# A change to a kernel

A Trainium2 kernel in raw Bass. Each change is traced through the code before it is run; then its result is given, and at the end why.

## The inputs

From the reference program:

~~~python
D_MODEL = 1024
BATCH = 1
SEQ = 256
DEPTH = 2
N_META = 16
D_MIX = D_MODEL
POOL_WIDTH = D_MIX // 4
POOL_WINDOWS = (2, 4, 8, 16)
POOL_GROUP = POOL_WIDTH // len(POOL_WINDOWS)
CONV_WIDTH = D_MIX // 4
CONV_K = 3
GLA_WIDTH = D_MIX // 2
GLA_HEADS = 4
GLA_DV = GLA_WIDTH // GLA_HEADS
GLA_DK = GLA_DV // 2
GLA_KW = GLA_HEADS * GLA_DK
GLA_GATE_RANK = 16
GLA_TAU = 16.0
GLA_CHUNK = 64
D_FF = 2816
FFN_RESID = 0.5
EPS = 1e-6
PROJ_SIZES = (POOL_WIDTH, CONV_WIDTH, CONV_WIDTH, CONV_WIDTH, GLA_KW, GLA_KW, GLA_WIDTH, GLA_GATE_RANK, GLA_WIDTH)
D_PROJ = sum(PROJ_SIZES)
kernel_name = 'hymba_pool_conv_gla_macaron_block'
_drawn_inputs = setup_inputs
def setup_inputs(seed: int = 0) -> dict:
    key = jax.random.key(seed)
    ks = jax.random.split(key, 22)
    f32 = jnp.float32
    nrm = lambda k, shape, s: jax.random.normal(k, shape, f32) * s
    gain = lambda k, shape: 1.0 + 0.02 * jax.random.normal(k, shape, f32)
    return {
        'x': nrm(ks[0], (BATCH, SEQ, D_MODEL), 1.0),
        'meta': nrm(ks[1], (N_META, D_MODEL), 1.0),
        'ffn1_pre': gain(ks[2], (DEPTH, D_MODEL)),
        'ffn1_post': gain(ks[3], (DEPTH, D_MODEL)),
        'ffn1_wg': nrm(ks[4], (DEPTH, D_MODEL, D_FF), D_MODEL ** -0.5),
        'ffn1_wu': nrm(ks[5], (DEPTH, D_MODEL, D_FF), D_MODEL ** -0.5),
        'ffn1_wd': nrm(ks[6], (DEPTH, D_FF, D_MODEL), D_FF ** -0.5),
        'mix_pre': gain(ks[7], (DEPTH, D_MODEL)),
        'mix_post': gain(ks[8], (DEPTH, D_MODEL)),
        'w_in': nrm(ks[9], (DEPTH, D_MODEL, D_PROJ), D_MODEL ** -0.5),
        'pool_w': nrm(ks[10], (DEPTH, len(POOL_WINDOWS), POOL_GROUP, POOL_GROUP), POOL_GROUP ** -0.5),
        'pool_scale': gain(ks[11], (DEPTH, POOL_WIDTH)),
        'conv_w': nrm(ks[12], (DEPTH, CONV_K, CONV_WIDTH), CONV_K ** -0.5),
        'gla_w2': nrm(ks[13], (DEPTH, GLA_GATE_RANK, GLA_KW), GLA_GATE_RANK ** -0.5),
        'gla_b2': nrm(ks[14], (DEPTH, GLA_KW), 0.01),
        'gla_norm': gain(ks[15], (DEPTH, GLA_WIDTH)),
        'w_out': nrm(ks[16], (DEPTH, D_MIX, D_MODEL), D_MIX ** -0.5),
        'ffn2_pre': gain(ks[17], (DEPTH, D_MODEL)),
        'ffn2_post': gain(ks[18], (DEPTH, D_MODEL)),
        'ffn2_wg': nrm(ks[19], (DEPTH, D_MODEL, D_FF), D_MODEL ** -0.5),
        'ffn2_wu': nrm(ks[20], (DEPTH, D_MODEL, D_FF), D_MODEL ** -0.5),
        'ffn2_wd': nrm(ks[21], (DEPTH, D_FF, D_MODEL), D_FF ** -0.5),
    }
def setup_inputs(seed=0):
    import zlib
    import numpy as np
    out = dict(_drawn_inputs(seed))
    spreads = {}
    factors = {'ffn1_post': 3.232,
     'mix_post': 2.691,
     'pool_scale': 12.181,
     'gla_b2': 8.0,
     'gla_norm': 13.593,
     'ffn2_pre': 4.072,
     'ffn2_post': 16.417}
    for name, (base, spread) in spreads.items():
        noise = np.random.default_rng([zlib.crc32(name.encode()), seed]).standard_normal(out[name].shape)
        drawn = base * np.exp(spread * noise) if base else spread * noise
        out[name] = __import__('jax').numpy.asarray(drawn.astype(out[name].dtype))
    for name, factor in factors.items():
        out[name] = (out[name] * factor).astype(out[name].dtype)
    return out
~~~

## The kernel

This version passes the check below. Parts that the changes do not touch are left out, as marked.

~~~python
from contextlib import ExitStack
import numpy as np
import concourse.bass as bass
from concourse import mybir
ALU = mybir.AluOpType
ACT = mybir.ActivationFunctionType
F32 = mybir.dt.float32
F32R = mybir.dt.float32r
I32 = mybir.dt.int32
U32 = mybir.dt.uint32
P = 128
NMETA = 16
D = 1024
KT = D // P
FF = 2816
FT = FF // P
GROUPS = FT // 2
HEADS = 4
EPS = 1e-6
RING = 4
UNIT = 2048
DOWN_K = (6, 6, 5, 5)
# ... lines 23 to 29 stand in the diff
OUT = {name: n + 1 for n, name in enumerate(("q", "k", "pool", "cb", "cc", "cu", "g0", "g1"))}
EVACS = len(OUT)
POOL_WINDOWS = (2, 4, 8, 16)
BASE = 4
LEVELS = (8, 16, 32)
MASKED = 1 + len(LEVELS)
TAILED = 3
# ... lines 37 to 51 left out
def trunk(nc, x, meta, ffn1_pre, ffn1_post, ffn1_wg, ffn1_wu, ffn1_wd, mix_pre, mix_post, w_in,
# ... lines 53 to 55 left out
    T = SEQ + NMETA
    DEPTH = w_in.shape[0]
# ... lines 58 to 60 left out
    u0 = 0
    for layer in range(DEPTH):
        for kind in ("ffn1", "mix", "ffn2"):
            last = layer == DEPTH - 1
            phases.append(dict(
                kind=kind, layer=layer, u0=u0, b=len(phases),
                f=2 * layer + (kind == "ffn2"),
                m=layer,
                t_in=NMETA if last and kind == "ffn2" else 0,
                t_out=NMETA if last and kind != "ffn1" else 0))
            u0 += MIX_UNITS if kind == "mix" else FFN_UNITS
# ... lines 72 to 77 left out
    with ctx:
        def sb(name, shape, dt=F32):
            return ctx.enter_context(nc.sbuf_tensor(name, shape, dt))
        def sem(name):
            return ctx.enter_context(nc.semaphore(name))
        h = sb("h", [P, KT, T])
        x_hi = sb("x_hi", [P, KT, T], F32R)
# ... lines 85 to 87 left out
        raw = sb("raw", [P, RING, UNIT])
        w_hi = sb("w_hi", [P, RING, UNIT], F32R)
        w_lo = sb("w_lo", [P, RING, UNIT], F32R)
        cst = sb("cst", [P, P + 2 * T + MASKED * 32])
        w_glow = sb("w_glow", [P, DEPTH * KT, NMETA])
        r_tok = sb("r_tok", [P, 3])
        ones = sb("ones", [P, T])
        par = sb("par", [P, P])
# ... lines 96 to 98 left out
        w2 = sb("w2", [NMETA, DEPTH, 256])
        wp = sb("wp", [P, DEPTH, 2, P])
        ident = cst[:, 0:P]
        inv_count = cst[:, P:P + 2 * T].rearrange("p (a t) -> p a t", a=2)
        sq_odd = sb("sq_odd", [P, 2, T])
        mean4 = sb("mean4", [P, T // 4])
        root4 = sb("root4", [P, T // 4])
        def mask(n, rows, cols):
            at = P + 2 * T + n * 32
            return cst[0:rows, at:at + cols].bitcast(U32)
# ... lines 109 to 115 left out
        def place(name, shape, dt=F32):
            n = 4 * int(np.prod(shape[1:]))
            t = nc.alloc_sbuf_tensor_at(name, shape, dt, offset=arena_at + laid[0])
            laid[0] += n
            assert laid[0] <= arena_bytes, (name, laid[0], arena_bytes)
            return t
        hid_hi = place("hid_hi", [P, FT, T], F32R)
        hid_lo = place("hid_lo", [P, FT, T], F32R)
        gate = place("gate", [P, 2, 2, T])
        up = place("up", [P, 2, 2, T])
        laid[0] = 0
        x_tok = place("x_tok", [P, 2, D])
        meta_tok = place("meta_tok", [NMETA, D])
        par_rows = place("par_rows", [P, P])
        out_tok = place("out_tok", [P, 2, D])
        laid[0] = 0
        q = place("q", [P, 2, T])
        k = place("k", [P, 2, T])
        v = place("v", [P, 4, T])
        b = place("b", [P, 2, T])
        la = place("la", [P, 2, T])
        lt = place("lt", [P, 2, T])
        dec = place("dec", [P, 2, 2, T])
        qd = place("qd", [P, 2, 2, T])
        kd = place("kd", [P, 2, 2, T])
        v_tok = place("v_tok", [P, 3, 512])
        s_all = place("s_all", [P, 2, HEADS, T])
        s_c = place("s_c", [P, 2, 4, 32])
        s_last = place("s_last", [TAIL, 2, 2, TAIL])
        g_out = place("g_out", [P, 4, T])
        c_cu = place("c_cu", [P, 2, T])
        yq_hi = place("yq_hi", [P, 4, T], F32R)
        yq_lo = place("yq_lo", [P, 4, T], F32R)
        mid = place("mid", [P, 2, T // BASE])
        z_pad = place("z_pad", [P, 2, 2 + T])
        glow = z_pad[0:NMETA, 0, 2:2 + T]
        y_tmp = sq_odd
# ... lines 153 to 161 left out
        ps = ctx.enter_context(nc.psum_tensor("ps", [P, 8, 512], F32))
        raw_in = [sem(f"raw_in{i}") for i in range(RING)]
        unit_hi = sem("unit_hi")
        unit_lo = sem("unit_lo")
        unit_used = sem("unit_used")
        ident_in = sem("ident_in")
        gain_in = sem("gain_in")
        par_in = sem("par_in")
# ... lines 170 to 175 stand in the diff
        zeroed = sem("zeroed")
        ones_set = sem("ones_set")
        ends_tr = sem("ends_tr")
        staged = [sem(f"staged{i}") for i in range(4)]
        par_ready = sem("par_ready")
        h_ready = sem("h_ready")
        xh_ready = sem("xh_ready")
# ... lines 183 to 199 left out
        hid_lo_ready = sem("hid_lo_ready")
# ... lines 201 to 235 left out
        glow_in = sem("glow_in")
        glow_ready = sem("glow_ready")
# ... lines 238 to 244 left out
        C = {}
        rows = [("ffn1_pre", ffn1_pre, KT), ("ffn1_post", ffn1_post, KT), ("mix_pre", mix_pre, KT),
# ... lines 247 to 249 left out
        n_rows = 0
        for name, _, per in rows:
            C[name] = (n_rows, per)
            n_rows += DEPTH * per
        n_first = DEPTH * rows[0][2]
        def col(name, layer, i):
            base, per = C[name]
            c = base + layer * per + i
            return par[:, c:c + 1]
        def load_rows(eng, name, src, per, landed):
            r0 = C[name][0]
# ... lines 261 to 264 left out
            eng.dma_start(par_rows[r0:r0 + DEPTH * per, :], by_tile).then_inc(landed, 16)
# ... lines 266 to 269 left out
        def squares(blk, pair):
            if phases[blk]["kind"] == "mix":
                return sq_odd if pair % 2 else sq_even
            return sq_all[:, 2 * pair:2 * pair + 2]
        def spread(ph_t0, n):
            w = (T - ph_t0) // 4
            src = ps[:, 4:8, 0:w]
            return src if n == 1 else src.unsqueeze(1).to_broadcast([P, n, 4, w])
        def last_of(ph, what):
            return ph["u0"] + what + 1 + RING
        UP_UNITS = 2 * GROUPS
        def job_bank(j):
            return 4 + 2 * (j % 2)
        @block.sync
        def _(sp):
            def load(slot, value, *copies):
                sp.wait_ge(unit_lo, value)
                for dst, src in copies:
                    sp.dma_start(dst, src).then_inc(raw_in[slot], 16)
# ... lines 289 to 295 stand in the diff
                        sp.dma_start(x_tok[:, tt, cols], x[0, tt * P:(tt + 1) * P, cols]).then_inc(x_in[half], 16)
                    if half:
                        sp.dma_start(dst[:, 0, ks], wg[:, ks, 0:256]).then_inc(raw_in[0], 16)
                    sp.dma_start(dst[:, 1, ks], wu[:, ks, 0:256]).then_inc(raw_in[0] if half else first_in, 16)
            def other_rows():
                for name, src, per in rows[1:]:
                    load_rows(sp, name, src, per, par_in)
            def constant_loads():
                sp.dma_start(cst[:, P:], consts[:, P:]).then_inc(masks_in, 16)
                sp.dma_start(w2[:, :, :], gla_w2.rearrange("l r n -> r l n")).then_inc(mix_in, 16)
                for l in range(DEPTH):
                    sp.dma_start(w_glow[:, l * KT:(l + 1) * KT, :],
                                 w_in[l].rearrange("(k p) n -> p k n", p=P)[:, :, C_GLOW:C_GLOW + NMETA])\
                      .then_inc(glow_in, 16)
                sp.wait_ge(zeroed, 1)
                for g in range(2):
                    sp.dma_start(wp[g * 64:g * 64 + 64, :, :, g * 64:g * 64 + 64].rearrange("c l a d -> c (l a) d"),
                                 pool_w.rearrange("l (a g) c d -> g c (l a) d", g=2)[g]).then_inc(mix_in, 16)
            for ph in phases:
                u0, layer = ph["u0"], ph["layer"]
                if ph["kind"] != "mix":
                    wg, wu, wd = weights(ph)
                    def up_unit(j, value, cols):
                        slot = (u0 + j) % RING
                        dst = raw[:, slot].rearrange("p (s k n) -> p s k n", s=2, k=4)
                        ks = slice(4 * (j % 2), 4 * (j % 2) + 4)
                        load(slot, value, (dst[:, 0], wg[:, ks, cols]), (dst[:, 1], wu[:, ks, cols]))
                    for j in range(2):
                        if j == 0 and u0 == 0:
# ... lines 325 to 336 stand in the diff
                            slot = (u0 + UP_UNITS + j) % RING
                            dst = raw[:, slot, 0:nk * 256].rearrange("p (k n) -> p k n", k=nk)
                            cols = bass.ds(i * 256, 256)
                            load(slot, i * 4 + (u0 + UP_UNITS + j + 1),
                                 (dst[:, 0:3], wd[:, k0:k0 + 3, cols]), (dst[:, 3:nk], wd[:, k0 + 3:k0 + nk, cols]))
                            k0 += nk
                else:
                    wi = w_in[layer].rearrange("(k p) n -> p k n", p=P)
                    wo = w_out[layer].rearrange("(k p) n -> p k n", p=P)
                    def block_unit(j, w, k0, nk, c0, n):
                        slot = (u0 + j) % RING
                        dst = raw[:, slot, 0:nk * n].rearrange("p (k n) -> p k n", k=nk)
                        half = nk // 2
                        load(slot, u0 + j + 1, (dst[:, 0:half], w[:, k0:k0 + half, c0:c0 + n]),
                             (dst[:, half:nk], w[:, k0 + half:k0 + nk, c0:c0 + n]))
                    block_unit(0, wi, 0, 4, C_QK, 512)
                    block_unit(1, wi, 4, 4, C_QK, 512)
                    for j, (_, c0) in enumerate(PROJ):
                        block_unit(2 + j, wi, 0, 8, c0, 256)
                    for j in range(4):
                        block_unit(10 + j, wo, 4 * (j % 2), 4, 512 * (j // 2), 512)
            for n, (half, tt) in enumerate(((0, 0), (0, 1), (1, 0), (1, 1))):
                cols = slice(half * 512, half * 512 + 512)
                sp.wait_ge(staged[n], 1)
                sp.dma_start(out[0, tt * P:(tt + 1) * P, cols], out_tok[:, tt, cols]).then_inc(done_out, 16)
            sp.wait_ge(done_out, 64)
        @block.scalar
        def _(act):
# ... lines 365 to 369 left out
            load_rows(act, *rows[0], gain_in)
# ... lines 371 to 374 left out
            def high(slot, n, arrived, free):
                act.wait_ge(raw_in[slot], arrived)
                act.wait_ge(unit_used, free)
                act.activation(w_hi[:, slot, 0:n], raw[:, slot, 0:n], ACT.Copy).then_inc(unit_hi, 1)
            def high_unit(u, n):
                high(u % RING, n, 32 * (u // RING + 1), u + 1)
            def split_h(bnd, gain, layer, t0):
                for kk in range(KT):
                    act.wait_ge(h_ready, 8 * bnd + kk + 1)
                    act.activation(x_hi[:, kk, t0:T], h[:, kk, t0:T], ACT.Copy,
                                   scale=col(gain, layer, kk)).then_inc(xh_ready, 1)
                    act.activation(f[:, kk, t0:T], h[:, kk, t0:T], ACT.Square).then_inc(sq_ready, 1)
            def pair_evac(blk, pair, bank, t0, sem_, count):
                src = ps[:, bank:bank + 2, 0:T - t0]
                mix = phases[blk]["kind"] == "mix"
                if pair < 3:
                    act.wait_ge(sem_, count)
                    if pair == 2 and mix:
                        act.wait_ge(sq_used, 2 * phases[blk]["m"] + 1)
                    dst = squares(blk, pair)
                    act.activation(dst[:, :, t0:T], src, ACT.Square).then_inc(sq_pair, 1)
                    act.activation(f[:, 2 * pair:2 * pair + 2, t0:T], src, ACT.Copy).then_inc(pair_out, 1)
# ... lines 397 to 404 left out
            def high_x(kk):
                act.wait_ge(h_ready, kk + 1)
                act.activation(x_hi[:, kk, :], h[:, kk, :], ACT.Copy, scale=col("ffn1_pre", 0, kk)).then_inc(xh_ready, 1)
            def first_high(half):
                tiles = lambda w: w[:, 0].rearrange("p (s n) -> p s n", s=2)[:, :, 512 * half:512 * half + 512]
                if half:
                    act.wait_ge(raw_in[0], 32)
                else:
                    act.wait_ge(first_in, 32)
# ... lines 414 to 440 stand in the diff
                    fi = ph["f"]
                    def group(parity, ua, i4, i32, idx, dst, first=False):
                        high(ua % RING, UNIT, i32 + 32 * (ua // RING + 1), i4 + (ua + 1))
                        if first:
                            load_table(ACT.Silu)
                        act.wait_ge(gate_ready, idx)
                        act.activation(gate[:, parity, :, t0:T], gate[:, parity, :, t0:T], ACT.Silu)\
                           .then_inc(silu_done, 1)
                        high((ua + 1) % RING, UNIT, i32 + 32 * ((ua + 1) // RING + 1), i4 + (ua + 2))
                        act.wait_ge(hid_mul, idx)
                        act.activation(dst, up[:, parity, :, t0:T], ACT.Copy).then_inc(hid_hi_ready, 1)
                    group(0, u0 + RING, 0, 0, GROUPS * fi + 1, hid_hi[:, 0:2, t0:T], first=True)
                    with act.Fori(0, GROUPS // 2) as i:
                        for g in (1, 2):
                            group(g % 2, u0 + 2 * g + RING, i * 4, i * 32, i * 2 + (GROUPS * fi + g + 1),
                                  hid_hi[:, bass.ds(i * 4 + 2 * g, 2), t0:T])
                    d0 = u0 + UP_UNITS
                    for pair in range(KT // 2):
                        last_pair = pair == KT // 2 - 1
                        if last_pair:
                            load_table(ACT.Sqrt)
                        for j in range(4):
                            u = d0 + 4 * pair + j + RING
                            if not last_pair:
                                high_unit(u, DOWN_K[j] * 256)
                            elif j < 3 and bnd < NB - 1:
                                high_unit(u, UNIT)
                        pair_evac(bnd, pair, 4 + 2 * (pair % 2), t0, unit_used, last_of(ph, UP_UNITS + 4 * pair + 3))
                else:
                    m, t1 = ph["m"], ph["t_out"]
                    def ahead(j):
                        high_unit(u0 + j, UNIT)
# ... lines 473 to 521 left out
                    act.activation(r_tok[:, 0:2].unsqueeze(2),
# ... lines 523 to 570 left out
                    for a in range(4):
                        act.wait_ge(y_ready, 6 * m + a + 3)
                        high_y(x_hi[:, 4 + a, :], y_head[:, a, :])
# ... lines 574 to 577 left out
                    for pair in range(2):
                        pair_evac(bnd, pair, 2 * pair, t1, unit_used, last_of(ph, 11))
# ... lines 580 to 587 left out
            for n, bank in enumerate((0, 2, 1)):
                act.wait_ge(ends_tr, 2 + KT + n + 1)
# ... lines 590 to 592 left out
        def _(v_):
            own = [0]
            def mark(ins):
                ins.then_inc(dve, 1)
                own[0] += 1
                return own[0]
            def low(slot, n, count):
                v_.wait_ge(unit_hi, count)
                v_.tensor_tensor(w_lo[:, slot, 0:n], raw[:, slot, 0:n], f32(w_hi[:, slot, 0:n]), ALU.subtract)\
                  .then_inc(unit_lo, 1)
            def low_unit(u, n):
                low(u % RING, n, u + 1)
            def tok(r, a, t0):
                return r[:, t0:T].unsqueeze(1).to_broadcast([P, a, T - t0])
            def new_h(bnd, post, pre, layer, layer_pre, t0, final):
                def low_x(kk):
                    v_.wait_ge(xh_ready, 8 * bnd + kk + 1)
                    v_.scalar_tensor_tensor(x_lo[:, kk, t0:T], h[:, kk, t0:T], col(pre, layer_pre, kk),
                                            f32(x_hi[:, kk, t0:T]), ALU.mult, ALU.subtract).then_inc(xl_ready, 1)
                c = {}
                def scale(kk, n):
# ... lines 614 to 616 left out
                    c[kk] = c[kk + n - 1] = mark(v_.tensor_tensor(fq, fq, spread(t0, n), ALU.mult))
                def add(kk):
                    v_.wait_ge(dve, c[kk])
                    v_.scalar_tensor_tensor(h[:, kk, t0:T], f[:, kk, t0:T], col(post, layer, kk),
                                            h[:, kk, t0:T], ALU.mult, ALU.add).then_inc(h_ready, 1)
# ... lines 622 to 628 left out
                if not final:
# ... lines 630 to 632 left out
                    if phases[bnd]["kind"] == "mix":
# ... lines 634 to 636 left out
                        for j in range(4):
                            rows_ = slice(32 * j, 32 * j + NMETA)
                            last = v_.tensor_tensor(glow[:, j * w4:(j + 1) * w4], ps[rows_, 5, 0:w4], root4[rows_, 0:w4],
                                                    ALU.mult)
                        last.then_inc(glow_out, 1)
            def invert(root, count, done, t0):
                w4 = (T - t0) // 4
                v_.wait_ge(root, count)
# ... lines 645 to 651 stand in the diff
                    last = v_.tensor_scalar(par[:, cs], par[:, cs], 0.5, None, ALU.mult)
                c = mark(last)
                v_.wait_ge(dve, c)
                v_.sem_inc(par_ready, 1)
            v_.memset(ones[:, :], 1.0).then_inc(ones_set, 1)
            v_.memset(eps[:, :], EPS).then_inc(eps_set, 1)
            for _ in range(RING):
                v_.sem_inc(unit_lo, 1)
            v_.sem_inc(up_evac, 1)
            v_.sem_inc(up_evac, 1)
            def first_low(half):
                tiles = lambda w: w[:, 0].rearrange("p (s n) -> p s n", s=2)[:, :, 512 * half:512 * half + 512]
                if half:
                    v_.wait_ge(unit_hi, 1)
                else:
                    v_.wait_ge(first_hi, 1)
                v_.tensor_tensor(tiles(w_lo), tiles(raw), f32(tiles(w_hi)), ALU.subtract)\
                  .then_inc(unit_lo if half else first_lo, 1)
            v_.wait_ge(ends_tr, 1)
            v_.tensor_copy(par[:, 0:n_first], ps[:, 7, T:T + n_first]).then_inc(par_ready, 1)
            def low_x(kk):
# ... lines 673 to 692 stand in the diff
                u0, layer, bnd, t0 = ph["u0"], ph["layer"], ph["b"], ph["t_in"]
                low_unit(u0 + 3, UNIT)
                if ph["kind"] != "mix":
                    fi = ph["f"]
                    def group(parity, ua, i4, idx, first=False):
                        low(ua % RING, UNIT, i4 + (ua + 1))
                        if first:
# ... lines 700 to 703 left out
                        v_.tensor_tensor(gate[:, parity, :, t0:T], ps[:, bank:bank + 2, 0:T - t0],
                                         tok(r_pre, 2, t0), ALU.mult).then_inc(gate_ready, 1)
                        v_.tensor_tensor(up[:, parity, :, t0:T], ps[:, bank + 2:bank + 4, 0:T - t0],
                                         tok(r_pre, 2, t0), ALU.mult).then_inc(up_evac, 1)
                        low((ua + 1) % RING, UNIT, i4 + (ua + 2))
                    group(0, u0 + RING, 0, GROUPS * fi + 1, first=True)
                    with v_.Fori(0, GROUPS // 2) as i:
# ... lines 711 to 722 stand in the diff
                            u = d0 + 4 * pair + j + RING
                            if not last_pair:
# ... lines 725 to 730 stand in the diff
                    def ahead(j):
                        low_unit(u0 + j, UNIT)
                    def by_block(x_, bs, n):
                        return x_[:, :, 0:n].rearrange("p a (n s) -> p a n s", s=bs)
                    def exponents(j):
                        if j >= 2:
                            v_.wait_ge(q_dec, JOBS * m + j - 1)
                            v_.wait_ge(k_dec, JOBS * m + j - 1)
                        d = dec[:, j % 2]
                        if j == 0:
                            bb = by_block(b, BASE, T)
                            c = mark(v_.tensor_tensor(mid[:, :, :], bb[:, :, :, 0], bb[:, :, :, BASE - 1], ALU.add))
                            v_.wait_ge(dve, c)
                            ref = mid[:, :, :].unsqueeze(3).to_broadcast([P, 2, T // BASE, BASE])
                            v_.scalar_tensor_tensor(by_block(d, BASE, T), ref, -0.5, bb, ALU.mult, ALU.add)\
                              .then_inc(dec_arg, 1)
                        elif j < JOBS - 1:
# ... lines 748 to 750 left out
                            ref = bb[:, :, :, hf - 1:hf].to_broadcast([P, 2, n // bs, hf])
# ... lines 752 to 754 left out
                        else:
                            ref = b[:, :, 2 * P - 1:2 * P]
                            v_.tensor_tensor(d[:, :, 0:2 * P], ref.to_broadcast([P, 2, 2 * P]), b[:, :, 0:2 * P],
                                             ALU.subtract)
                            v_.tensor_tensor(d[:, :, 2 * P:T], b[:, :, 2 * P:T], ref.to_broadcast([P, 2, TAIL]),
# ... lines 760 to 768 left out
                    def k_decay(j):
# ... lines 770 to 774 left out
                        v_.tensor_tensor(keys(kd[:, j % 2]), keys(k), keys(d), ALU.mult).then_inc(k_dec, 1)
                    def take_scores(j):
# ... lines 777 to 781 left out
                        last = v_.copy_predicated(
                            s_c[:, :, :, :], mask(j, P, 32).unsqueeze(1).unsqueeze(1).to_broadcast([P, 2, 4, 32]), src)
                        if j < TAILED:
                            last = v_.copy_predicated(
                                s_last[:, :, :, :],
                                mask(j, TAIL, TAIL).unsqueeze(1).unsqueeze(1).to_broadcast([TAIL, 2, 2, TAIL]),
                                ps[0:TAIL, bank:bank + 2, P:P + 2 * TAIL].rearrange("p r (a t) -> p r a t", a=2))
                        last.then_inc(cp_out, 1)
                    def low_y(n, kk, src):
                        v_.wait_ge(y_hi, 8 * m + n)
                        hi, lo = (yq_hi, yq_lo) if kk < 4 else (x_hi, x_lo)
                        v_.tensor_tensor(lo[:, kk, :], src, f32(hi[:, kk, :]), ALU.subtract).then_inc(y_lo, 1)
                    def out_of_psum(name, dst, bank, used, by=r_pre):
                        v_.wait_ge(unit_used, last_of(ph, used))
                        v_.tensor_tensor(dst, ps[:, bank:bank + 2, 0:T], tok(by, 2, 0), ALU.mult).then_inc(m_evac, 1)
# ... lines 797 to 802 left out
                    v_.scalar_tensor_tensor(q[:, :, :], ps[:, 0:2, 0:T], 0.125, tok(r_pre, 2, 0), ALU.mult, ALU.mult)\
# ... lines 804 to 807 left out
                    c = mark(v_.scalar_tensor_tensor(flat(la), flat(la), 0.0, flat(lt), ALU.min, ALU.subtract))
                    v_.wait_ge(dve, c)
                    for a in range(2):
                        c = mark(v_.tensor_tensor_scan(b[:, a, :], ones[:, 0:T], la[:, a, :], 0.0, ALU.mult, ALU.add))
# ... lines 812 to 844 left out
                    for a in range(2):
                        v_.wait_ge(y_hi, 8 * m + a + 1)
                        v_.scalar_tensor_tensor(yq_lo[:, a, :], ps[:, 2 + a, 0:T], col("pool_scale", layer, a),
                                                f32(yq_hi[:, a, :]), ALU.mult, ALU.subtract).then_inc(y_lo, 1)
                    v_.wait_ge(m_evac, EVACS * m + OUT["cc"])
                    v_.wait_ge(unit_used, last_of(ph, 7))
                    v_.tensor_tensor(z_pad[:, :, 2:2 + T], ps[:, 0:2, 0:T], c_cu[:, :, :], ALU.mult).then_inc(m_evac, 1)
# ... lines 852 to 861 left out
                    for a in range(2):
                        v_.wait_ge(dve, c - 1 + a)
                        v_.tensor_tensor(c_cu[:, a, :], c_cu[:, a, :], c_b[:, a, :], ALU.mult).then_inc(y_ready, 1)
# ... lines 865 to 882 left out
                    for a in range(4):
                        v_.tensor_tensor(y_head[:, a, :], y_head[:, a, :], ps[:, 4 + a, 0:T], ALU.mult).then_inc(y_ready, 1)
# ... lines 885 to 897 left out
            v_.wait_ge(ends_tr, 2 + KT + 4)
            v_.tensor_copy(out_tok[:, 1, 512:1024], ps[:, 3, :]).then_inc(staged[3], 1)
        @block.gpsimd
        def _(pool):
# ... lines 902 to 904 left out
            for ph in phases:
                bnd, t0 = ph["b"], ph["t_in"]
                if ph["kind"] != "mix":
                    fi = ph["f"]
                    def group(parity, idx, dst_hi, dst_lo):
                        pool.wait_ge(silu_done, idx)
                        pool.wait_ge(up_evac, idx + 2)
                        pool.tensor_tensor(up[:, parity, :, t0:T], gate[:, parity, :, t0:T],
                                           up[:, parity, :, t0:T], ALU.mult).then_inc(hid_mul, 1)
# ... lines 914 to 921 left out
                else:
# ... lines 923 to 969 left out
                    own(pool.tensor_tensor(y_tmp[lo_, 1, :], win_a[lo_, 1, now], inv_count[lo_, 1], ALU.mult))
                    own(pool.tensor_tensor(win_b[hi_, 1, now], win_a[hi_, 1, now], win_a[hi_, 1, back(8)], ALU.add))
                    own(pool.tensor_tensor(y_tmp[hi_, 1, :], win_b[hi_, 1, now], inv_count[hi_, 1], ALU.mult))
# ... lines 973 to 978 left out
        def _(pe):
# ... lines 980 to 983 left out
            def unit(slot, count, view, k_list, m_list, bank, xs, t0, k_first, k_last, high=None, low=None,
                     m_sets=None, after=None, before_last=None, at=-1, between=None):
                pe.wait_ge(unit_lo, count)
                xh, xl = xs
                m_sets = m_sets or [m_list]
                def low_part(kk, kg, ms_):
                    pe.wait_ge(*low(kg))
                    for mm in ms_:
                        last = pe.matmul(ps[:, bank + mm, 0:T - t0], view(w_hi, kk, mm), xl[:, kg, t0:T],
                                         start=False, stop=kg == k_last)
                    return last
                for n, ms_ in enumerate(m_sets):
                    for kk, kg in enumerate(k_list):
                        if before_last and n == len(m_sets) - 1 and kk == at % len(k_list):
                            before_last()
                        outs = [ps[:, bank + mm, 0:T - t0] for mm in ms_]
                        if high:
                            pe.wait_ge(*high(kg))
                        for o, mm in zip(outs, ms_):
                            if not high:
                                last = mm3(o, view(w_hi, kk, mm), view(w_lo, kk, mm), xh[:, kg, t0:T], xl[:, kg, t0:T],
                                           kg == k_first, kg == k_last)
                            else:
                                pe.matmul(o, view(w_hi, kk, mm), xh[:, kg, t0:T], start=kg == k_first, stop=False)
                                pe.matmul(o, view(w_lo, kk, mm), xh[:, kg, t0:T], start=False, stop=False)
                        if high and kk:
                            low_part(kk - 1, kg - 1, ms_)
                    if high:
                        last = low_part(kk, kg, ms_)
                    if after and n < len(m_sets) - 1 and after[n] is not None:
# ... lines 1014 to 1017 left out
            def up_view(slot):
                def view(w, kk, mm):
                    tiles = w[:, slot].rearrange("p (s k n) -> p s k n", s=2, k=4)
                    return tiles[:, mm // 2, kk, (mm % 2) * P:(mm % 2 + 1) * P]
                return view
            def k_view(slot, nk, n):
                def view(w, kk, mm):
                    return w[:, slot, 0:nk * n].rearrange("p (k n) -> p k n", k=nk)[:, kk, mm * P:(mm + 1) * P]
                return view
# ... lines 1027 to 1038 left out
            def sum_pair(blk, t0, pair):
                pe.wait_ge(sq_pair, 5 * blk + pair + 1)
                mix = phases[blk]["kind"] == "mix"
                if pair == 0 and mix:
                    pe.wait_ge(pair_out, 4 * blk + 2)
                for n in range(2):
                    last = add_tile(3, squares(blk, pair)[:, n], t0, pair == 0 and n == 0, False)
                if pair < 2 and mix:
# ... lines 1047 to 1052 left out
            def opening(ph, view_of, t0):
                u0, bnd = ph["u0"], ph["b"]
# ... lines 1055 to 1066 left out
                def with_low(j):
                    view = view_of((u0 + j) % RING)
                    for kk in range(4):
                        kg = 4 * j + kk
                        if ph["kind"] == "mix" and kg == 2:
                            spread_pre()
                        if ph["kind"] == "mix" and kg == 5:
                            decay_gate()
                        pe.wait_ge(xl_ready, 8 * bnd + kg + 1)
                        for mm in range(4):
# ... lines 1077 to 1105 stand in the diff
                last.then_inc(ss_pre, 1)
                if ph["kind"] == "mix":
                    pe.wait_ge(glow_ready, 1)
                    w4 = T // 4
                    for kk in range(KT):
                        for j in range(4):
                            last = pe.matmul(ps[32 * j:32 * j + NMETA, 5, 0:w4], w_glow[:, ph["layer"] * KT + kk, :],
                                             h[:, kk, j * w4:(j + 1) * w4], start=kk == 0, stop=kk == KT - 1)
                    last.then_inc(glow_mm, 1)
                if bnd:
                    with_low(0)
                    if ph["kind"] != "mix":
                        spread_pre()
                    with_low(1)
                else:
                    with_low(1)
                    spread_pre()
            def stay_warm(bank, products):
                for _ in range(products):
                    pe.matmul(ps[:, bank, 0:T], ones[:, 0:P], ones[:, :], start=True, stop=True)
            for _ in range(RING):
                pe.sem_inc(unit_used, 1)
            pe.wait_ge(ones_set, 1)
            stay_warm(0, WARM_START)
            pe.wait_ge(ident_in, 16)
# ... lines 1131 to 1148 stand in the diff
                xs = (x_hi, x_lo)
                if ph["kind"] != "mix":
                    fi = ph["f"]
                    def group(parity, ja, i4, idx):
                        pe.wait_ge(up_evac, idx)
                        for j in range(2):
                            u = u0 + ja + j
                            unit(u % RING, i4 + (u + 1 + RING), up_view(u % RING), range(4 * j, 4 * j + 4), range(4),
                                 4 * parity, xs, t0, 0, KT - 1)
# ... lines 1158 to 1165 stand in the diff
                    d0 = u0 + UP_UNITS
                    hid = (hid_hi, hid_lo)
                    pe.wait_ge(up_evac, GROUPS * fi + GROUPS + 1)
# ... lines 1169 to 1174 stand in the diff
                        for j, nk in enumerate(DOWN_K):
                            u = d0 + 4 * pair + j
                            kw = {}
                            if pair == 0:
                                kw = dict(high=hid_tile, low=hid_tile)
                            if pair == 3 and j == 3:
                                def all_sums():
# ... lines 1182 to 1185 left out
                            unit(u % RING, u + 1 + RING, k_view(u % RING, nk, 256), range(k0, k0 + nk), range(2),
                                 4 + 2 * (pair % 2), hid, t0, 0, FT - 1, **kw)
                            k0 += nk
                    sum_tile(bnd, t0, 1)
                    t_end = t0
                else:
# ... lines 1192 to 1194 left out
                    def part(name, bank, k0, k1):
                        u = u0 + 2 + names.index(name)
                        view = k_view(u % RING, 8, 256)
                        if k0 == 0:
                            pe.wait_ge(unit_lo, u + 1 + RING)
                        for kk in range(k0, k1):
                            for mm in range(2):
                                last = mm3(ps[:, bank + mm, 0:T], view(w_hi, kk, mm), view(w_lo, kk, mm), x_hi[:, kk, :],
# ... lines 1203 to 1211 left out
                    def job(j):
# ... lines 1213 to 1215 left out
                        def score(s0, rows, r, at, a, s, t):
                            h_ = slice(64 * r, 64 * r + 64)
                            n = t.stop - t.start
                            return pe.matmul(ps[s0:s0 + rows, bank + r, at:at + n], kd[h_, j % 2, a, s], qd[h_, j % 2, a, t],
# ... lines 1220 to 1251 left out
                    for hh in range(HEADS):
                        for ch in range(2):
                            pe.transpose(ps[:, ch, hh * P:(hh + 1) * P], v[:, hh, ch * P:(ch + 1) * P], ident)
                        pe.matmul(ps[0:TAIL, 6, hh * P:(hh + 1) * P], v[:, hh, 2 * P:T], ident, start=True, stop=True)
                    for ch in range(2):
                        pe.transpose(ps[:, 7, ch * P:(ch + 1) * P], r_pre[:, ch * P:(ch + 1) * P], ident)
                    pe.matmul(ps[0:TAIL, 7, 2 * P:3 * P], r_pre[:, 2 * P:T], ident, start=True, stop=True)\
# ... lines 1259 to 1320 left out
                    y_waits = dict(high=lambda kg: (y_hi, 8 * m + kg + 1), low=lambda kg: (y_lo, 8 * m + kg + 1))
# ... lines 1322 to 1335 left out
            for half in range(2):
                for tt in range(2):
                    for kk in range(4 * half, 4 * half + 4):
                        pe.wait_ge(h_ready, 8 * NB + kk + 1)
                        last = pe.transpose(ps[:, 2 * tt + half, (kk % 4) * P:(kk % 4 + 1) * P],
                                            h[:, kk, NMETA + tt * P:NMETA + (tt + 1) * P], ident)
                    last.then_inc(ends_tr, 1)
# ... lines 1343 to 1357 left out
~~~

## The check

Each version is built for the chip and then run in the instruction-level simulator with its race detector on. The run must end, and the outputs must be finite and agree with the reference within bounds. A version can fail by a data race, a semaphore race, a deadlock, NaN or inf, wrong values, a read of memory that it has not written, or a refusal by the build. The simulator fills memory that was never written with NaN and refuses most reads of bytes that still belong to an earlier tile.

## Change 1, to the kernel above

~~~diff
--- before.py
+++ after.py
@@ -23,7 +23,7 @@
 LOG_DECAY_MIN = -50.0
 MIX_UNITS = 14
 TAU = 16.0
-WARM_START, WARM_BOUNDARY = 6, 3
+WARM_START, WARM_BOUNDARY = 4, 3
 C_QK = 1024
 C_GLOW = 2048
 PROJ = (("v0", 1536), ("v1", 1792), ("pool", 0), ("cb", 256), ("cc", 512), ("cu", 768), ("g0", 2064), ("g1", 2320))
@@ -170,6 +170,7 @@
         masks_in = sem("masks_in")
         mix_in = sem("mix_in")
         x_in = [sem(f"x_in{i}") for i in range(2)]
+        meta_in = sem("meta_in")
         first_in = sem("first_in")
         first_hi = sem("first_hi")
         first_lo = sem("first_lo")
@@ -289,7 +290,7 @@
             def first_unit():
                 wg, wu, _ = weights(phases[0])
                 dst = raw[:, 0].rearrange("p (s k n) -> p s k n", s=2, k=4)
-                sp.dma_start(meta_tok[:, :], meta).then_inc(x_in[0], 16)
+                sp.dma_start(meta_tok[:, :], meta).then_inc(meta_in, 16)
                 for half in range(2):
                     cols, ks = slice(half * 512, half * 512 + 512), slice(2 * half, 2 * half + 2)
                     for tt in range(2):
@@ -325,12 +326,12 @@
                             first_unit()
                         else:
                             up_unit(j, u0 + j + 1, slice(0, 256))
-                        if j == 1 and u0 == 0:
-                            other_rows()
-                            constant_loads()
                     with sp.Fori(0, GROUPS // 2) as i:
                         for j in range(4):
                             up_unit(2 + j, i * 4 + (u0 + 2 + j + 1), bass.ds(i * 512 + 256 + 256 * (j // 2), 256))
+                    if u0 == 0:
+                        other_rows()
+                        constant_loads()
                     with sp.Fori(0, KT // 2) as i:
                         k0 = 0
                         for j, nk in enumerate(DOWN_K):
@@ -414,27 +415,30 @@
                 act.activation(tiles(w_hi), tiles(raw), ACT.Copy).then_inc(unit_hi if half else first_hi, 1)
             first_high(0)
             act.wait_ge(par_ready, 1)
-            for kk in range(4):
-                high_x(kk)
+            high_x(0)
+            high_x(1)
             first_high(1)
+            high_x(2)
+            high_x(3)
+            high_unit(1, UNIT)
             for kk in range(4, KT):
                 high_x(kk)
-            high_unit(1, UNIT)
             for kk in range(KT):
                 act.activation(f[:, kk, :], h[:, kk, :], ACT.Square).then_inc(sq_ready, 1)
+            high_unit(2, UNIT)
             act.wait_ge(eps_set, 1)
             load_table(ACT.Sqrt)
+            high_unit(3, UNIT)
             for ph in phases:
                 u0, layer, bnd, t0 = ph["u0"], ph["layer"], ph["b"], ph["t_in"]
                 if bnd:
                     split_h(bnd, {"ffn1": "ffn1_pre", "mix": "mix_pre", "ffn2": "ffn2_pre"}[ph["kind"]], layer, t0)
-                else:
-                    high_unit(u0 + 2, UNIT)
                 w4 = (T - t0) // 4
                 act.wait_ge(ss_pre, bnd + 1)
                 act.activation(mean4[:, 0:w4], ps[:, 4, 0:w4], ACT.Sqrt, bias=eps[:, :],
                                scale=1.0 / D).then_inc(pre_root, 1)
-                high_unit(u0 + 3, UNIT)
+                if bnd:
+                    high_unit(u0 + 3, UNIT)
                 act.wait_ge(pre_bc, bnd + 1)
                 act.activation(quarters(r_pre, t0), spread(t0, 1), ACT.Copy).then_inc(r_pre_out, 1)
                 if ph["kind"] != "mix":
@@ -645,7 +649,7 @@
                 v_.reciprocal(root4[:, 0:w4], mean4[:, 0:w4]).then_inc(done, 1)
             def other_parameters():
                 v_.wait_ge(ends_tr, 1 + KT + 1)
-                c = mark(v_.tensor_copy(par[:, n_first:n_rows], ps[:, 6, T + n_first:T + n_rows]))
+                c = mark(v_.tensor_copy(par[:, n_first:n_rows], ps[:, 2, n_first:n_rows]))
                 v_.wait_ge(dve, c)
                 for name in ("ffn1_post", "ffn2_post"):
                     cs = slice(C[name][0], C[name][0] + DEPTH * KT)
@@ -673,20 +677,24 @@
                 v_.wait_ge(xh_ready, kk + 1)
                 v_.scalar_tensor_tensor(x_lo[:, kk, :], h[:, kk, :], col("ffn1_pre", 0, kk),
                                         f32(x_hi[:, kk, :]), ALU.mult, ALU.subtract).then_inc(xl_ready, 1)
-            for kk in range(KT):
+            def first_h(kk):
                 v_.wait_ge(ends_tr, kk + 2)
                 v_.tensor_copy(h[:, kk, :], ps[:, kk, 0:T]).then_inc(h_ready, 1)
-                if kk == 3:
-                    first_low(0)
+            first_h(0)
+            first_h(1)
+            first_low(0)
+            first_h(2)
+            first_h(3)
             first_low(1)
             for kk in range(4):
                 low_x(kk)
+            for kk in range(4, KT):
+                first_h(kk)
             low_unit(1, UNIT)
             for kk in range(4, KT):
                 low_x(kk)
-            other_parameters()
+            low_unit(2, UNIT)
             invert(pre_root, 1, pre_inv, 0)
-            low_unit(2, UNIT)
             POST = {"ffn1": "ffn1_post", "mix": "mix_post", "ffn2": "ffn2_post"}
             PRE = {"ffn1": "ffn1_pre", "mix": "mix_pre", "ffn2": "ffn2_pre"}
             for ph in phases:
@@ -711,12 +719,6 @@
                         for g in (1, 2):
                             group(g % 2, u0 + 2 * g + RING, i * 4, i * 2 + (GROUPS * fi + g + 1))
                     d0 = u0 + UP_UNITS
-                    if bnd == 0:
-                        v_.wait_ge(glow_in, 16 * DEPTH)
-                        c0 = C["mix_pre"][0]
-                        v_.tensor_tensor(w_glow[:, :, :], w_glow[:, :, :],
-                                         par[:, c0:c0 + DEPTH * KT].unsqueeze(2).to_broadcast([P, DEPTH * KT, NMETA]),
-                                         ALU.mult).then_inc(glow_ready, 1)
                     for pair in range(KT // 2):
                         last_pair = pair == KT // 2 - 1
                         for j in range(4):
@@ -725,6 +727,13 @@
                                 low_unit(u, DOWN_K[j] * 256)
                             elif j < 3 and bnd < NB - 1:
                                 low_unit(u, UNIT)
+                        if bnd == 0 and pair == 1:
+                            other_parameters()
+                            v_.wait_ge(glow_in, 16 * DEPTH)
+                            c0 = C["mix_pre"][0]
+                            v_.tensor_tensor(w_glow[:, :, :], w_glow[:, :, :],
+                                             par[:, c0:c0 + DEPTH * KT].unsqueeze(2).to_broadcast([P, DEPTH * KT, NMETA]),
+                                             ALU.mult).then_inc(glow_ready, 1)
                     t_end = t0
                 else:
                     m, t_end = ph["m"], ph["t_out"]
@@ -1077,29 +1086,42 @@
                             last = pe.matmul(ps[:, mm, 0:T - t0], view(w_hi, kk, mm), x_lo[:, kg, t0:T],
                                              start=False, stop=kg == KT - 1)
                     last.then_inc(unit_used, 1)
-                for j in range(2):
+                def first_units():
+                    def products(w, j, k_list):
+                        view = view_of(j)
+                        for kk in k_list:
+                            kg = 4 * j + kk
+                            pe.wait_ge(xh_ready, kg + 1)
+                            for mm in range(4):
+                                pe.matmul(ps[:, mm, 0:T], view(w, kk, mm), x_hi[:, kg, :],
+                                          start=kg == 0 and w is w_hi, stop=False)
+                    pe.wait_ge(first_hi, 1)
+                    products(w_hi, 0, (0, 1))
+                    first_tiles(4)
+                    pe.wait_ge(first_lo, 1)
+                    products(w_lo, 0, (0, 1))
+                    pe.wait_ge(unit_hi, 1)
+                    products(w_hi, 0, (2, 3))
+                    pe.wait_ge(unit_lo, 1 + RING)
+                    products(w_lo, 0, (2, 3))
+                    with_low(0)
+                    pe.wait_ge(unit_hi, 2)
+                    products(w_hi, 1, range(4))
+                    pe.wait_ge(unit_lo, 2 + RING)
+                    products(w_lo, 1, range(4))
+                if bnd == 0:
+                    first_units()
+                for j in range(2 if bnd else 0):
                     slot = (u0 + j) % RING
                     view = view_of(slot)
-                    if bnd or j:
-                        pe.wait_ge(unit_lo, u0 + j + 1 + RING)
+                    pe.wait_ge(unit_lo, u0 + j + 1 + RING)
                     for kk in range(4):
                         kg = 4 * j + kk
-                        if bnd == 0 and kg == 0:
-                            pe.wait_ge(first_lo, 1)
-                        if bnd == 0 and kg == 2:
-                            pe.wait_ge(unit_lo, 1 + RING)
                         pe.wait_ge(xh_ready, 8 * bnd + kg + 1)
                         for mm in range(4):
                             o = ps[:, mm, 0:T - t0]
                             pe.matmul(o, view(w_hi, kk, mm), x_hi[:, kg, t0:T], start=kg == 0, stop=False)
                             pe.matmul(o, view(w_lo, kk, mm), x_hi[:, kg, t0:T], start=False, stop=False)
-                    if bnd == 0 and j == 0:
-                        with_low(0)
-                if bnd == 0:
-                    pe.wait_ge(par_in, 16 * (len(rows) - 1))
-                    pe.wait_ge(h_ready, KT)
-                    pe.transpose(ps[:, 6, T:T + n_rows], par_rows[0:n_rows, :], ident[0:n_rows, 0:n_rows])\
-                      .then_inc(ends_tr, 1)
                 pe.wait_ge(sq_ready, 8 * bnd + 8)
                 for kk in range(KT):
                     last = add_tile(4, f[:, kk], t0, kk == 0, kk == KT - 1)
@@ -1131,18 +1153,19 @@
             pe.wait_ge(gain_in, 16)
             pe.transpose(ps[:, 7, T:T + n_first], par_rows[0:n_first, :], ident[0:n_first, 0:n_first])\
               .then_inc(ends_tr, 1)
+            pe.wait_ge(meta_in, 16)
             for kk in range(KT):
-                if kk == 0:
-                    pe.wait_ge(x_in[0], 48)
-                if kk == 4:
-                    pe.wait_ge(x_in[1], 32)
                 if kk == KT - 1:
                     pe.wait_ge(par_ready, 1)
                 pe.transpose(ps[:, kk, 0:NMETA], meta_tok[:, kk * P:(kk + 1) * P], ident[0:NMETA, 0:NMETA])
-                for tt in range(2):
-                    last = pe.transpose(ps[:, kk, NMETA + tt * P:NMETA + (tt + 1) * P],
-                                        x_tok[:, tt, kk * P:(kk + 1) * P], ident)
-                last.then_inc(ends_tr, 1)
+            def first_tiles(k0):
+                pe.wait_ge(x_in[k0 // 4], 32)
+                for kk in range(k0, k0 + 4):
+                    for tt in range(2):
+                        last = pe.transpose(ps[:, kk, NMETA + tt * P:NMETA + (tt + 1) * P],
+                                            x_tok[:, tt, kk * P:(kk + 1) * P], ident)
+                    last.then_inc(ends_tr, 1)
+            first_tiles(0)
             pe.wait_ge(h_ready, 4)
             for ph in phases:
                 u0, layer, bnd, t0 = ph["u0"], ph["layer"], ph["b"], ph["t_in"]
@@ -1158,8 +1181,6 @@
                     pe.wait_ge(up_evac, GROUPS * fi + 1)
                     opening(ph, up_view, t0)
                     pe.wait_ge(r_pre_out, bnd + 1)
-                    if bnd == 0:
-                        pe.wait_ge(par_ready, 2)
                     with pe.Fori(0, GROUPS // 2) as i:
                         for g in (1, 2):
                             group(g % 2, 2 * g, i * 4, i * 2 + (GROUPS * fi + g + 1))
@@ -1169,6 +1190,10 @@
                     def hid_tile(kg):
                         return (hid_lo_ready, GROUPS * fi + kg // 2 + 1 + 2)
                     for pair in range(KT // 2):
+                        if pair == 2 and bnd == 0:
+                            pe.wait_ge(par_in, 16 * (len(rows) - 1))
+                            pe.transpose(ps[:, 2, 0:n_rows], par_rows[0:n_rows, :], ident[0:n_rows, 0:n_rows])\
+                              .then_inc(ends_tr, 1)
                         if pair >= 2:
                             pe.wait_ge(pair_out, 4 * bnd + pair - 1)
                         k0 = 0
~~~

### Trace

1. The diff, hunk by hunk.
- Constants: `WARM_START` 6 to 4, fewer warm products in bank 0.
- Semaphores: new `meta_in`; the `meta_tok` load increments it instead of `x_in[0]`.
- SP: `other_rows()` and `constant_loads()` move from before the `Fori` of up-unit loads to after it. Touches `par_rows`, `cst`, `w2`, `w_glow`, `wp`.
- ACT prologue: `high_x`, `first_high(1)` and `high_unit(1..3)` are reordered.
- DVE `other_parameters`: source becomes `ps[:, 2, n_first:n_rows]`.
- DVE prologue: `first_h` is split around `first_low`; `low_unit(2)` precedes `invert`; `other_parameters` and the `w_glow` scaling move after pair 1 of down phase 0.
- PE opening: `first_units()` for bnd 0; the parameter transpose and its waits on `par_in` and `h_ready` leave.
- PE prologue: all meta transposes first, then `first_tiles(0)`. `first_tiles(4)` comes inside `first_units`.
- PE phase 0: `par_ready` 2 wait removed; parameter transpose to bank 2 before down pair 2.

2. Start of `x_in` and `meta_in`. `meta_in` receives one DMA, 16, and PE waits for 16. Each `x_in[half]` receives two DMAs, 32, and PE waits for 32. Both are full totals.

3. Can the new prologue hang? ACT: `first_high(0)`, `par_ready` 1, `high_x(0)` and `high_x(1)` on `h_ready` 1 and 2. DVE: `first_h(0)`, `first_h(1)` on `ends_tr` 2 and 3, then `first_low(0)`, then tiles 2 and 3. PE has issued `first_tiles(0)`, giving `ends_tr` 5, and waits for `h_ready` 4. DVE's `first_low(0)` needs `first_hi`, supplied at the start of ACT. So `h_ready` reaches 4 and PE proceeds.
PE then needs `first_hi` 1 and `xh_ready` 2, both available, runs `first_tiles(4)` and takes `ends_tr` to 9. DVE's `first_low(1)` needs `unit_hi` 1, and `low_x(3)` needs `xh_ready` 4; ACT gives both before depending on tile 4. `first_h(4)` needs `ends_tr` 6. The chain closes.

4. Unit counts. `unit_hi` goes 1 (unit 0), 2, 3, 4 for units 1, 2, 3. `low_unit(1)` waits 2, `low_unit(2)` waits 3 and the loop's `low_unit(u0 + 3)` waits 4. `high_unit(3)` needs `unit_used` 4, which is the initial RING. PE waits `unit_lo` 5 and 6 against initial 4 plus one each. Consistent. `unit_used` rises once in each `with_low`, as before.

5. PSUM in the prologue. Products write banks 0 to 3 after `h_ready` 4, hence after DVE read those banks. `first_tiles(4)` writes banks 4 to 7. Does `add_tile(4, ...)` hit bank 4 while DVE copies it? It follows `sq_ready` 8, which ACT posts after reading all of `h`; `h_ready` 8 is inside that chain. Bank 7's parameter columns are read by DVE before `par_ready` 1, for which PE waits before the kk = 7 meta transpose.

6. The later transpose. PE writes `ps[:, 2, 0:n_rows]` before down pair 2. Bank 2 last held the up values of group 10. Pair 0 waited `hid_lo_ready` for kg 21, which lies downstream of that group's DVE evacuation. `ends_tr` becomes 10, and `other_parameters` waits 1 + 8 + 1 = 10. DVE reaches it after lowering up to unit d0 + 11, while PE needs only units to d0 + 7 before the transpose. No cycle there.

7. The moved load of `par_rows`: what shares its bytes now? The arena resets with `laid[0] = 0` after `hid_hi`, `hid_lo`, `gate`, `up`. Then `x_tok` takes 2 * 1024 * 4 = 8192 bytes, `meta_tok` 4096, and `par_rows` lies at 12288 to 12800. With T = 272, one `hid_hi` tile is 1088 bytes and `hid_hi` spans 0 to 23936. Tile 11 is 11968 to 13056. So `par_rows` lies wholly within `hid_hi[:, 11, :]`, columns 80 to 207.

8. When does the DMA write? `other_rows()` is now issued after the Fori's last load, i = 4, j = 3, with wait value 16 + 0 + 2 + 3 + 1 = 22 on `unit_lo`. That is initial 4 plus eighteen lowered units, 0 to 17. ACT writes `hid_hi` tiles 10 and 11 in group 5, the Fori's i = 2, g = 1: `i * 4 + 2 * g` = 10. By unit 17, ACT has passed group 5 in its in-order stream. The parameter rows therefore land after the hidden values and replace them on partitions n_first = 16 and up, for the rows loaded.

9. Does anything keep PE's reads apart from this write? The down projection, pair 0, reads `hid[0][:, kg]` for kg 0 to 21, tile 11 included (j = 1, k 6 to 11). Its waits are `unit_lo`, `up_evac` and `hid_lo_ready`. The first wait on `par_in` is at `if pair == 2 and bnd == 0`, after pairs 0 and 1 have read tile 11. The down-unit loads sit behind `other_rows` on SP, but the Trainium skill, in DMA: Bandwidth & Descriptors, says that completion is not FIFO per issuing engine and only the completion semaphore gives the order. No wait on `par_in` stands between the row DMAs and PE's reads of the same bytes.

10. Was that safe before? The load was issued before any group, and the removed lines `pe.wait_ge(par_in, ...)`, the opening transpose and `pe.wait_ge(par_ready, 2)` kept `hid_hi` traffic behind its consumption. All three protections left with the move. Had the write landed early, pairs 0 to 3 would still multiply parameter values in place of hidden ones, so values would be wrong as well.

11. Remaining moves. `cst`, `w2`, `w_glow` and `wp` are separate allocations outside the arena. `w_glow` scaling waits `glow_in` 16 * DEPTH and PE waits `glow_ready`. `par` columns of the posts are first used in `new_h`, after `other_parameters` on DVE. These hold on the printed lines.

12. Weighing: the overlap in steps 7 and 8 exists on every schedule, and no wait on `par_in` comes ahead of the pair 0 and 1 reads of `hid_hi[:, 11]`. Wrong values are the second consequence. The forecast is a data race in SBUF, met in phase 0's down projection.

Verdict before the run: it fails with a data race (chance of passing: 3 in 100).

### Result

The version failed with a data race.

~~~text
RaceCondition: Single-core race (core 0)
WRITE(par_rows_56) without proper synchronization with prior op READ(hid_hi_50) which is Pool instruction #18, but this WRITE is only synchronized with Pool instructions through #17. The current op is SDMA packets on HWDGE queue of SP (qSPDynamicHW) engines 0,1,2,3,4,5,6,7,8,9,10,11,12,13,14,15 (#50 on engine 0).
Prior Instruction I-2721 :  PL TensorTensor out=[dt.float32r@hid_lo_51_set:R[Pool_tmp_2732][[5984, 128], [1, 544]]] in=[dt.float32@up_53_set+544:[[1088, 128], [1, 544]], dt.float32@hid_hi_50_set:R[Pool_tmp_2730][[5984, 128], [1, 544]]] op=AluOpType.subtract  update:S[hid_lo_ready]++1
Current Instruction I-138 :  SP DMACopy out=[dt.float32@par_rows_56_set+2048:[[128, 16], [1, 128]]] in=[dt.float32@in_ffn1_post_set:[[128, 16], [1, 128]]] queue=qSPDynamicHW mode=Copy oob_is_err=True cce_op=AluOpType.bypass single_packet=False ant_dge_precooked=True  update:S[par_in]+=16
~~~

## Trying a fix

Steps 7 to 9 found it: `par_rows` (`par_rows_56`) shares bytes with `hid_hi[:, 11]`. The row DMA I-138, from `ffn1_post`, is unordered with Pool #18's read of `hid_hi_50`; step 9 named only PE's reads. The rows need bytes outside the FFN tensors.

~~~diff
--- before.py
+++ after.py
@@ -124,8 +124,8 @@
         gate = place("gate", [P, 2, 2, T])
         up = place("up", [P, 2, 2, T])
+        par_rows = place("par_rows", [P, P])
         laid[0] = 0
         x_tok = place("x_tok", [P, 2, D])
         meta_tok = place("meta_tok", [NMETA, D])
-        par_rows = place("par_rows", [P, P])
         out_tok = place("out_tok", [P, 2, D])
         laid[0] = 0
~~~

`par_rows` moves to bytes 56576 to 57088, past `up`. The mix tensors already reach 62384, so the arena assert holds. There it overlaps `yq_lo`, written only after DVE has waited for `ends_tr` 10, which the transpose posts. `out_tok` starts 512 bytes earlier, still within tile 11 and late in the kernel. The remaining risks are an alias in a left-out line and a second fault behind this race; both look small. Chance of passing: 82 in 100.

The patched version passed the check.

The run confirms the forecast: no race, deadlock or wrong value is left in the simulator; the patched version was not run on a chip. The patch cures the fault, because 56576 to 57088 lies past `up` and no printed FFN tensor covers it. It adds no wait and gives up no part of the change. That no left-out line conflicts on those bytes was a guess, which the pass supports. No other printed place needs mending.

## Why change 1 failed

The rule, from the message and the code: a DMA write needs a wait or an explicit drain that covers every earlier compute reader of its bytes, not only their writer. The wait for `unit_lo` 22 covers ACT's `hid_hi` write of group 5, but not the Pool subtract that then reads the tiles. Previously the loads came before the groups, and the opening's `par_in` wait and transpose, with `par_ready` 2, kept the groups behind the last use of `par_rows`. A chip would be harmed: even after Pool's read, the rows replace hidden values that PE multiplies (not run).

The trace in hindsight. The forecast named the right kind of failure. Step 7 decided it with the byte overlap, and step 8 gave the right wait value, 22. Step 12 is false in "met in phase 0's down projection": the reported pair is met during the up groups, the DMA write against Pool's subtract. Step 9 names only PE's reads, which come later; the Pool reader was missed. The wrong values named second are absent from the patched version, whose `par_rows` lies past `up`. Its pass, with the rest of the change kept, settles for the simulator the doubts about the prologue order, bank 2 and deadlock in steps 3 to 6. The lines of the Pool subtract were left out, but `hid_lo_ready` and `hid_hi_ready` are printed.

To carry over. When a load into an overlaid arena is moved later, compute which bytes of the other overlay it covers, then check, for every reader and writer of those bytes on each engine, that it is either covered by a wait ahead of the load or itself held back until the loaded data has been used.
